# A change to a kernel

A Trainium2 kernel in Tile. Each change is traced through the code before it is run; then its result is given, and at the end why.

## The inputs

From the reference program:

~~~python
D_MODEL = 1024
BATCH = 1
SEQ = 2048
DEPTH = 1
CONV_CH = D_MODEL // 4
CONV_GROUPS = 4
CONV_WIDTH = 31
RET_VDIM = 64
RET_KDIM = RET_VDIM // 2
RET_HEADS = (3 * D_MODEL // 8) // RET_VDIM
RET_CHUNK = 128
ATT_HDIM = 64
ATT_HEADS = (3 * D_MODEL // 8) // ATT_HDIM
DILATED_BRANCHES = ((128, 1), (512, 4), (2048, 16))
ATT_BLOCK = 128
N_BUCKETS = 32
MAX_DISTANCE = 2048
D_FF = 4 * D_MODEL
EPS = 1e-6
ROPE_BASE = 10000.0
NEG_INF = -1e30
RET_W = RET_HEADS * RET_VDIM
ATT_W = ATT_HEADS * ATT_HDIM
MIX_W = CONV_CH + RET_W + ATT_W
IN_SIZES = (2 * CONV_CH, RET_HEADS * RET_KDIM, RET_HEADS * RET_KDIM, RET_W, RET_W, ATT_W, ATT_W, ATT_W)
IN_W = sum(IN_SIZES)
IN_SPLITS = [sum(IN_SIZES[:i + 1]) for i in range(len(IN_SIZES) - 1)]
kernel_name = "hybrid_conv_retention_dilated_attn"
F32 = jnp.float32
_drawn_inputs = setup_inputs
def setup_inputs(seed: int = 0) -> dict:
    key = jax.random.key(seed)
    ks = jax.random.split(key, 15)
    nrm = lambda k, shape: jax.random.normal(k, shape, F32)
    return {
        "x": nrm(ks[0], (BATCH, SEQ, D_MODEL)),
        "norm1_g": 1.0 + 0.02 * nrm(ks[1], (DEPTH, D_MODEL)),
        "w_in": nrm(ks[2], (DEPTH, D_MODEL, IN_W)) * D_MODEL ** -0.5,
        "conv_w": nrm(ks[3], (DEPTH, CONV_WIDTH, CONV_CH)) * CONV_WIDTH ** -0.5,
        "conv_b": 0.02 * nrm(ks[4], (DEPTH, CONV_CH)),
        "conv_g": 1.0 + 0.02 * nrm(ks[5], (DEPTH, CONV_CH)),
        "ret_g": 1.0 + 0.02 * nrm(ks[6], (DEPTH, RET_W)),
        "q_g": 1.0 + 0.02 * nrm(ks[7], (DEPTH, ATT_HDIM)),
        "k_g": 1.0 + 0.02 * nrm(ks[8], (DEPTH, ATT_HDIM)),
        "w_out": nrm(ks[9], (DEPTH, MIX_W, D_MODEL)) * MIX_W ** -0.5,
        "norm2_g": 1.0 + 0.02 * nrm(ks[10], (DEPTH, D_MODEL)),
        "w_ff1": nrm(ks[11], (DEPTH, D_MODEL, D_FF)) * D_MODEL ** -0.5,
        "w_ff2": nrm(ks[12], (DEPTH, D_FF, D_MODEL)) * D_FF ** -0.5,
        "rel_bias": 0.1 * nrm(ks[13], (N_BUCKETS, ATT_HEADS)),
    }
def setup_inputs(seed=0):
    import zlib
    import numpy as np
    out = dict(_drawn_inputs(seed))
    spreads = {}
    factors = {'norm1_g': 3.174,
     'conv_b': 19.315,
     'conv_g': 60.84,
     'ret_g': 7.328,
     'q_g': 8.0,
     'k_g': 8.0,
     'norm2_g': 10.65,
     'rel_bias': 23.417}
    for name, (base, spread) in spreads.items():
        noise = np.random.default_rng([zlib.crc32(name.encode()), seed]).standard_normal(out[name].shape)
        drawn = base * np.exp(spread * noise) if base else spread * noise
        out[name] = __import__('jax').numpy.asarray(drawn.astype(out[name].dtype))
    for name, factor in factors.items():
        out[name] = (out[name] * factor).astype(out[name].dtype)
    return out
~~~

## The kernel

This version passes the check below. Parts that the changes do not touch are left out, as marked.

~~~python
import math
from contextlib import ExitStack, nullcontext
import numpy as np
import concourse.bass as bass
from concourse import mybir
from concourse._compat import with_exitstack
F32 = mybir.dt.float32
F32R = mybir.dt.float32r
I32 = mybir.dt.int32
AF = mybir.ActivationFunctionType
ALU = mybir.AluOpType
AX = mybir.AxisListType
PSUM = bass.MemoryType.PSUM
DRAM = bass.MemoryType.DRAM
P = 128
D = 1024
KT = D // P
S = 2048
NT = S // P
# ... lines 20 to 23 left out
HEADS = 6
W3 = 384
# ... lines 26 to 28 left out
TW = 384
HALF = 1024
GAP = 2
B3 = 6
MW = 1
LATE = 2
AHEAD = 2
WB = 6
UNITS = 24
LAST = 8
# ... lines 39 to 45 stand in the diff
    const = ctx.enter_context(tc.tile_pool(name="const", bufs=1))
    small = ctx.enter_context(tc.tile_pool(name="small", bufs=4))
    dram = ctx.enter_context(tc.tile_pool(name="dram", bufs=1, space=DRAM))
    qkT_d = [[dram.tile([P, 2, CH], F32, name=f"qkT_d{p}_{c}") for c in range(4)] for p in range(3)]
    v_d = dram.tile([S, W3], F32, name="v_d")
# ... lines 51 to 56 stand in the diff
              [dram.tile([P, 1, CH], F32, name=f"hid_d{h}_{j}_3")] for j in range(NP)] for h in range(2)]
    w2s_d = [[dram.tile([P, 2, CH], F32, name=f"w2s_d{j}_{n}") for n in range(2)] for j in range(NP)]
    def load_const(src, shape, name):
        t = const.tile(shape, F32, name=name)
        nc.sync.dma_start(out=t[:], in_=src)
        return t
    ones = const.tile([P, 1], F32, name="ones")
    nc.vector.memset(ones[:], 1.0)
    g1t = load_const(g1, [P, KT], "g1t")
    rstd = const.tile([P, NT], F32, name="rstd")
    rhalf = const.tile([P, NT], F32, name="rhalf")
    power = const.tile([P, 1], F32, name="power")
# ... lines 69 to 71 left out
    def bc(ap, shape, axis):
        return ap.unsqueeze(axis).to_broadcast(shape)
    psA = ctx.enter_context(tc.tile_pool(name="psA", bufs=2, space=PSUM))
    consA = ctx.enter_context(tc.tile_pool(name="consA", bufs=1))
    stage = ctx.enter_context(tc.tile_pool(name="stage", bufs=3))
# ... lines 77 to 86 left out
    def load_a(src, shape, name, pool=consA):
        t = pool.tile(shape, F32, name=name)
        nc.sync.dma_start(out=t[:], in_=src)
        return t
    w_load = [None]
    def split_weights(c0, n, pool, tag):
        hi, lo = [], []
        for k0 in range(0, KT, 2):
            raw = stage.tile([P, 2, 512], F32, tag="raw", name=f"wraw{c0}_{k0}")
            load = nc.sync.dma_start(out=raw[:, :, :n],
                                     in_=w_in[k0 * P:(k0 + 2) * P, c0:c0 + n].rearrange("(u p) c -> p u c", p=P))
            for u in range(2):
                k = k0 + u
                a = pool.tile([P, n], F32R, tag=tag, name=f"whi{c0}_{k}")
                b = pool.tile([P, n], F32R, tag=tag, name=f"wlo{c0}_{k}")
                nc.scalar.activation(out=a[:], in_=raw[:, u, :n], func=AF.Copy, scale=g1t[:, k:k + 1])
                nc.vector.scalar_tensor_tensor(out=b[:], in0=raw[:, u, :n], scalar=g1t[:, k:k + 1],
                                               in1=a[:].bitcast(F32), op0=ALU.mult, op1=ALU.subtract)
                hi.append(a)
                lo.append(b)
# ... lines 107 to 120 stand in the diff
        with behind_weights():
            nc.sync.dma_start(out=xn[:], in_=x[i * P:(i + 1) * P, :])
        return xn
    def split_x(xs, n=KT):
        hh = hp.tile([P, KT, P], F32R, tag="h", name="hh")
        hl = hp.tile([P, KT, P], F32R, tag="h", name="hl")
        for k in range(0, KT, n):
            ks = slice(k, k + n)
            nc.scalar.activation(out=hh[:, ks], in_=xs[:, ks], func=AF.Copy)
            nc.vector.tensor_tensor(out=hl[:, ks], in0=xs[:, ks], in1=hh[:, ks].bitcast(F32), op=ALU.subtract)
        return hh, hl
    def gemm(ps, hs, ws):
        hh, hl = hs
        wh, wl = ws
        for k in range(KT):
            for m, (a, b) in enumerate(((hh, wh), (hh, wl), (hl, wh))):
                nc.tensor.matmul(ps, a[:, k, :], b[k][:], start=(k == 0 and m == 0), stop=(k == KT - 1 and m == 2))
    def bias_bands(b):
        bands = stage.tile([33, TW], F32, tag="raw", name="bands")
        nc.sync.dma_start(out=bands[:], in_=bands_c[:, b, :])
        for h0 in range(0, HEADS, 2):
            bt = stage.tile([P, 2, TW], F32, tag="raw", name="bt")
            for u in range(2):
                pb = psA.tile([P, 512], F32, tag="c", name="pb", bufs=1)
                nc.tensor.matmul(pb[:, :TW], rb[:, h0 + u:h0 + u + 1].to_broadcast([33, P]), bands[:],
                                 start=True, stop=True)
                nc.scalar.activation(out=bt[:, u, :], in_=pb[:, :TW], func=AF.Copy)
            for u in range(2):
# ... lines 149 to 156 stand in the diff
    ident = load_const(ident_c, [P, P], "ident")
    g2t = load_const(g2, [P, KT], "g2t")
    xn_first.append(load_xn(1))
    w_ret = [split_weights(512 + g * W3, W3, wp, "w") for g in range(3)]
    cwt = load_a(conv_w, [P, 2, TAPS], "cwt", cv1)
    cbt = load_a(conv_b, [P, 2], "cbt", cv1)
    cgh = load_a(conv_g, [P, 2], "cgh", cv1)
    nc.vector.tensor_scalar(out=cgh[:], in0=cgh[:], scalar1=0.5, scalar2=None, op0=ALU.mult)
    grp = load_a(groups_c[:, 0:2], [P, 2], "grp", cv1)
    rb = cv1.tile([33, HEADS], F32, name="rb")
# ... lines 167 to 169 left out
    gq = load_a(qk_g[0], [P, 64], "gq")
    gk = load_a(qk_g[1], [P, 64], "gk")
    nc.vector.scalar_tensor_tensor(out=gq[:], in0=gq[:], scalar=-0.125, in1=gk[:],
                                   op0=ALU.mult, op1=ALU.mult)
    decay = load_a(decay_c, [P, 4, HEADS], "decay", cv1)
    causal = load_a(causal_c, [P, P], "causal", cv1)
    blocks4 = load_a(groups_c[:, 2:6], [P, 4], "blocks4", cv1)
    retg = load_a(ret_g, [P, W3], "retg", cv1)
    st8 = cv1.tile([P, 2, 64], F32, name="st8")
    nc.vector.memset(st8[:], 0.0)
    def conv_chunk(c):
        cbuf = cbufs[c]
        accs = [cv1.tile([P, CH], F32, tag=f"acc{j}", name=f"acc{j}")[:] for j in range(2)]
        for w in range(TAPS):
            for j in range(2):
                src = cbuf[:, j, w:w + CH]
                if w == 0:
                    nc.vector.tensor_scalar(out=accs[j], in0=src, scalar1=cwt[:, j, 0:1],
                                            scalar2=cbt[:, j:j + 1], op0=ALU.mult, op1=ALU.add)
                else:
                    nc.vector.scalar_tensor_tensor(out=accs[j], in0=src, scalar=cwt[:, j, w:w + 1],
                                                   in1=accs[j], op0=ALU.mult, op1=ALU.add)
            if w % 2 == 1:
                yield
        for _ in range(2):
            yield
        pm = psA.tile([P, 512], F32, tag="c", name="pm", bufs=1)
# ... lines 197 to 203 left out
        nc.vector.tensor_scalar(out=ms[:], in0=pm[:, 0:16], scalar1=EPS, scalar2=None, op0=ALU.add)
        rc = small.tile([P, 16], F32, tag="rc", name="rc", bufs=2)
        rsqrt(rc[:], ms[:], 16)
        for _ in range(2):
            yield
        for j in range(2):
            pr = psA.tile([P, 512], F32, tag="c", name="pr", bufs=1)
# ... lines 211 to 221 left out
            nc.vector.scalar_tensor_tensor(out=th, in0=th, scalar=1.0, in1=hn,
                                           op0=ALU.add, op1=ALU.mult)
            nc.sync.dma_start(out=mix_d[j][c // 2][:, (c % 2) * CH:(c % 2 + 1) * CH], in_=th)
        yield
    def conv_part(i):
        hs = hq[i]
# ... lines 228 to 230 left out
        nc.vector.tensor_scalar(out=ms[:], in0=ms[:], scalar1=1.0 / D, scalar2=EPS, op0=ALU.mult, op1=ALU.add)
        rsqrt(rstd[:, i:i + 1], ms[:], 1)
        nc.vector.tensor_scalar(out=rhalf[:, i:i + 1], in0=rstd[:, i:i + 1], scalar1=0.5, scalar2=None,
                                op0=ALU.mult)
        ps = psA.tile([P, 512], F32, tag="mm", name="ps")
        gemm(ps[:], hs, w_conv)
        aa = cvp.tile([P, CONV], F32, tag="aa", name="aa")
        nc.scalar.activation(out=aa[:], in_=ps[:, 0:CONV], func=AF.Copy, scale=rhalf[:, i:i + 1])
        th = cvp.tile([P, CONV], F32, tag="th", name="th")
        nc.scalar.activation(out=th[:], in_=ps[:, CONV:2 * CONV], func=AF.Tanh, scale=rhalf[:, i:i + 1])
        last[0] = nc.vector.scalar_tensor_tensor(out=aa[:], in0=th[:], scalar=1.0, in1=aa[:],
                                       op0=ALU.add, op1=ALU.mult)
        yield
        pt = psA.tile([P, 512], F32, tag="pt", name="ptc")
        for j in range(2):
            nc.tensor.transpose(pt[:, j * P:(j + 1) * P], aa[:, j * P:(j + 1) * P], ident[:])
# ... lines 247 to 259 left out
    def retain(i):
# ... lines 261 to 264 left out
        ps = psA.tile([P, 512], F32, tag="mm", name="ps")
        gemm(ps[:, :W3], hs, w_ret[0])
        raw = rp.tile([P, W3], F32, tag="raw", name="rraw")
# ... lines 268 to 280 left out
        ps = psA.tile([P, 512], F32, tag="mm", name="ps")
# ... lines 282 to 287 left out
        ps = psA.tile([P, 512], F32, tag="mm", name="ps")
# ... lines 289 to 296 left out
        pt = psA.tile([P, 512], F32, tag="pt", name="ptr")
# ... lines 298 to 304 left out
        for h in range(HEADS):
            n, c = (P, 0) if h < 4 else (64, 2 * P)
            nc.scalar.activation(out=qm[0:n, h, :], in_=pt[0:n, c:c + P], func=AF.Copy,
                                 scale=blocks4[0:n, h % 4:h % 4 + 1])
# ... lines 309 to 314 left out
        for a, (h0, h1, n) in enumerate(((0, 4, P), (4, 6, 64))):
            sp = psA.tile([P, 512], F32, tag="s", name="rsp")
# ... lines 317 to 356 left out
        ro = rp.tile([P, W3], F32, tag="ro", name="ro", bufs=1)
        last[0] = nc.vector.tensor_tensor(out=ro[:].rearrange("p (h d) -> p h d", h=HEADS),
                                in0=po[:, :W3].rearrange("p (h d) -> p h d", h=HEADS),
                                in1=bc(rr[:], [P, HEADS, 64], 2), op=ALU.mult)
        nc.gpsimd.tensor_tensor(out=ro[:], in0=ro[:], in1=sg[:], op=ALU.mult)
        yield
        pt = psA.tile([P, 512], F32, tag="pt", name="ptr2")
        for p in range(3):
            nc.tensor.transpose(pt[:, p * P:(p + 1) * P], ro[:, p * P:(p + 1) * P], ident[:])
        rm = rp.tile([P, 3, P], F32, tag="rm", name="rm", bufs=1)
        nc.scalar.activation(out=rm[:], in_=pt[:, :W3].rearrange("p (a t) -> p a t", a=3), func=AF.Copy)
# ... lines 368 to 370 left out
        yield
    conv_work = []
    last = [None]
    todo = []
    def some_conv(n):
        while n and conv_work:
            with tc.issue_after(last[0].ins):
                if next(conv_work[0], "end") == "end":
                    conv_work.pop(0)
                else:
                    n -= 1
    conv_of = [conv_part(i) for i in range(NT)]
    ret_of = [retain(i) for i in range(NT)]
    def go(g, taps=0):
        next(g, None)
        some_conv(taps)
    prefetch(0, 4)
    prefetch(1)
# ... lines 389 to 396 left out
    prefetch(2)
    for n in (0, 0, 0, 1):
        go(ret_of[n])
    for i in range(2, NT - 2):
# ... lines 401 to 408 left out
        prefetch(i + 1)
# ... lines 410 to 415 left out
    E2, E1, E0 = ret_of[NT - 3:]
    c1, c0 = conv_of[NT - 2:]
    w_att = []
    def att_weights(g):
        w_att.append(split_weights(1664 + g * W3, W3, wp, "w"))
    prefetch(NT - 1)
    go(c1)
    go(E2)
    go(c0, 1)
# ... lines 425 to 427 left out
    go(c0)
# ... lines 429 to 440 left out
    go(E1)
    go(E0)
    second = ExitStack()
    qkp = second.enter_context(tc.tile_pool(name="qkp", bufs=2, reuse_waits="tile"))
    def att_part(i):
        hs = hq[i]
        qk = []
        ss = small.tile([P, 2 * HEADS], F32, tag="ssq", name="ssq")
        for s in range(2):
# ... lines 450 to 456 stand in the diff
                                    in_=sq[:].rearrange("p (h d) -> p h d", h=HEADS), axis=AX.X, op=ALU.add)
            qk.append(raw)
            yield
        ms = small.tile([P, 12], F32, tag="ms12", name="ms12")
        nc.vector.tensor_scalar(out=ms[:], in0=ss[:], scalar1=1.0 / 64, scalar2=EPS,
                                op0=ALU.mult, op1=ALU.add)
        rq = small.tile([P, 12], F32, tag="rq", name="rq")
        rsqrt(rq[:], ms[:], 12)
        for s in range(2):
            v3 = qk[s][:].rearrange("p (h d) -> p h d", h=HEADS)
            nc.vector.tensor_tensor(out=v3, in0=v3, in1=bc(rq[:, s * HEADS:(s + 1) * HEADS], [P, HEADS, 64], 2),
                                    op=ALU.mult)
            if s == 0:
                nc.vector.tensor_tensor(out=v3, in0=v3, in1=bc(gq[:], [P, HEADS, 64], 1), op=ALU.mult)
# ... lines 471 to 477 stand in the diff
            pt = psA.tile([P, 512], F32, tag="pt", name="ptq")
            for p in range(3):
                nc.tensor.transpose(pt[:, p * P:(p + 1) * P], qk[s][:, p * P:(p + 1) * P], ident[:])
            tt = qkp.tile([P, 3, P], F32, tag="tt", name="tt")
            nc.scalar.activation(out=tt[:], in_=pt[:, :W3].rearrange("p (a t) -> p a t", a=3), func=AF.Copy)
# ... lines 483 to 497 stand in the diff
    go(att_of[0])
    go(att_of[1], 1)
    first.close()
    stk = ExitStack()
    skp = stk.enter_context(tc.tile_pool(name="skp", bufs=1, side="right", reuse_waits="tile"))
    qs = [skp.tile([P, S], F32R, name=f"qs{h}") for h in range(2)]
    khi = [skp.tile([P, S], F32R, name=f"khi{h}") for h in range(2)]
    klo = [skp.tile([P, S], F32R, name=f"klo{h}") for h in range(2)]
    tabp = stk.enter_context(tc.tile_pool(name="tabp", bufs=1, side="right", reuse_waits="tile"))
# ... lines 507 to 516 stand in the diff
        cs = slice(c * CH, (c + 1) * CH)
        for h in range(2):
            raw = stage.tile([P, 2, CH], F32, tag="raw", name="qkraw")
            for u in range(2):
                nc.sync.dma_start(out=raw[u * 64:(u + 1) * 64], in_=qkT_d[p][c][h * 64:(h + 1) * 64])
            def parts(h=h, raw=raw):
                with tc.issue_after(last[0].ins):
                    nc.vector.tensor_copy(out=qs[h][:, cs], in_=raw[:, 0, :])
                    nc.vector.tensor_copy(out=khi[h][:, cs], in_=raw[:, 1, :])
                nc.gpsimd.tensor_tensor(out=qs[h][64:P, cs], in0=raw[64:P, 0, :],
                                        in1=qs[h][64:P, cs].bitcast(F32), op=ALU.subtract)
                nc.gpsimd.tensor_tensor(out=klo[h][:, cs], in0=raw[:, 1, :], in1=khi[h][:, cs].bitcast(F32),
                                        op=ALU.subtract)
            if wait:
                todo.append([wait, parts])
            else:
                parts()
    go(att_of[0])
    for i in range(2, NT):
# ... lines 536 to 546 stand in the diff
    some_conv(100)
    second.close()
    proj.close()
    att = ExitStack()
    lp = att.enter_context(tc.tile_pool(name="lp", bufs=4, side="right", reuse_waits="tile"))
    vp = att.enter_context(tc.tile_pool(name="vp", bufs=4, side="right", reuse_waits="tile"))
    actp = ctx.enter_context(tc.tile_pool(name="actp", bufs=8, reuse_waits="tile"))
    wcp = ctx.enter_context(tc.tile_pool(name="wcp", bufs=WB, reuse_waits="tile"))
    late = ExitStack()
    otp = late.enter_context(tc.tile_pool(name="otp", bufs=2, reuse_waits="tile"))
    cp = late.enter_context(tc.tile_pool(name="cp", bufs=2, reuse_waits="tile"))
    sel = cp.tile([12, 3, P], F32R, tag="sel", name="sel", bufs=1)
    selw = stage.tile([12, 3, P], F32, tag="raw", name="selw")
    nc.sync.dma_start(out=selw[:], in_=sel_c)
    nc.gpsimd.tensor_copy(out=sel[:], in_=selw[:])
    def halves(raw, u, on_pool=False):
        nc.scalar.activation(out=u[:, 0, :], in_=raw, func=AF.Copy)
        sub = nc.gpsimd if on_pool else nc.vector
        sub.tensor_tensor(out=u[:, 1, :], in0=raw, in1=u[:, 0, :].bitcast(F32), op=ALU.subtract)
    def load_mix(k, H, c, pool, wait=0):
        u = pool.tile([P, 2, CH], F32R, tag="act", name=f"mix{k}")
        raw = stage.tile([P, CH], F32, tag="raw", name="mixraw")
# ... lines 569 to 572 left out
        if wait:
            todo.append([wait, behind])
        else:
            halves(raw[:], u)
        return u
    def load_wout(d):
        raw = stage.tile([P, KT, P], F32, tag="raw", name="woraw")
        nc.sync.dma_start(out=raw[:], in_=w_out[d])
        hi = wcp.tile([P, KT, P], F32R, tag="w", name="wohi")
        lo = wcp.tile([P, KT, P], F32R, tag="w", name="wolo")
        nc.scalar.activation(out=hi[:], in_=raw[:], func=AF.Copy)
        nc.vector.tensor_tensor(out=lo[:], in0=raw[:], in1=hi[:].bitcast(F32), op=ALU.subtract)
# ... lines 585 to 592 stand in the diff
        par = turn[0] % 2
        lts = {}
        if one:
            sps = [psA.tile([P, 512], F32, tag=("s", "mm")[par], name="sp")] * 2
        else:
            sps = [psA.tile([P, 512], F32, tag=("s", "mm")[h], name="sp") for h in range(2)]
        for h in range(2):
            sp = sps[h]
# ... lines 601 to 608 stand in the diff
            for u, (qsl, ksl, keys) in enumerate(blocks):
                c0, n = o + u * step, len(keys) * P
                lt = lp.tile([P, 256], F32, tag="lt", name="lt", bufs=14)
                last[0] = nc.vector.tensor_tensor_reduce(out=lt[:, :n], in0=sp[:, c0:c0 + n], in1=tab[:, h, w - n:w],
                                               scale=1.0, scalar=3.0e38, op0=ALU.add, op1=ALU.min,
                                               accum_out=mls[u][:, h:h + 1])
                last_exp[0] = nc.scalar.activation(out=lt[:, :n], in_=lt[:, :n], func=AF.Exp, scale=-1.0,
                                     bias=mls[u][:, h:h + 1], accum_out=mls[u][:, 2 + h:3 + h])
                lts[h, u] = lt
        yield
        if one:
            pts = [psA.tile([P, 512], F32, tag="pt", name="pt")] * 2
        else:
            pts = [psA.tile([P, 512], F32, tag="pt", name="pt") for _ in blocks]
        st = lp.tile([P, 8, P], F32, tag="st", name="st", bufs=2)
        place, users = {}, {}
        for u, (qsl, ksl, keys) in enumerate(blocks):
            nk = len(keys)
            for h in range(2):
                for c, kv in enumerate(keys):
# ... lines 629 to 631 left out
                    if h == 0:
                        users.setdefault(kv, []).append((u, c))
        for u, (qsl, ksl, keys) in enumerate(blocks):
            if u == 0 or not one:
                n = 4 if one else 2 * len(keys)
                src = pts[u][:, :n * P].rearrange("p (a q) -> p a q", q=P)
                if par if one else u == 0:
                    nc.scalar.activation(out=st[:, 4 * u:4 * u + n, :], in_=src, func=AF.Copy)
                else:
                    nc.vector.tensor_copy(out=st[:, 4 * u:4 * u + n, :], in_=src)
        yield
        po = psA.tile([P, 512], F32, tag=("o", "c")[par], name="po", bufs=1)
        order = sorted(users, key=lambda kv: -len(users[kv]))
        for i, kv in enumerate(order):
            use = users[kv]
            u0, n = use[0][0], len(use)
            for h in range(2):
                a = [place[u, h, c] for u, c in use]
                mv = st[:, a[0], :] if n == 1 else st[:, a[0]:a[1] + 1:a[1] - a[0], :]
                nc.tensor.matmul(po[h * 64:(h + 1) * 64, u0 * P:(u0 + n) * P],
# ... lines 652 to 657 stand in the diff
            nc.scalar.activation(out=dst, in_=pv, func=AF.Copy)
        yield
    def combine(p, g, oT):
        ml = cp.tile([P, 4, 3, 4], F32, tag="ml", name="mlq")
        nc.sync.dma_start(out=ml[:], in_=ml_d[p][g * CH:(g + 1) * CH].rearrange("(n k) b c -> k n b c", k=P))
        yield
        nm = ml[:, :, :, 0:2]
        mn = small.tile([P, 4, 2], F32, tag="mn", name="mn")
        nc.vector.tensor_reduce(out=mn[:], in_=nm.rearrange("p n b h -> p n h b"), axis=AX.X, op=ALU.min)
        e = small.tile([P, 4, 3, 2], F32, tag="e", name="e")
        for b in range(3):
            nc.vector.tensor_tensor(out=e[:, :, b, :], in0=mn[:], in1=nm[:, :, b, :], op=ALU.subtract)
        nc.scalar.activation(out=e[:], in_=e[:], func=AF.Exp)
        se = small.tile([P, 4, 3, 2], F32, tag="se", name="se")
        nc.vector.tensor_tensor(out=se[:], in0=e[:], in1=ml[:, :, :, 2:4], op=ALU.mult)
        den = small.tile([P, 4, 2], F32, tag="den", name="den")
        nc.vector.tensor_reduce(out=den[:], in_=se[:].rearrange("p n b h -> p n h b"), axis=AX.X, op=ALU.add)
# ... lines 675 to 677 left out
        whl = cp.tile([P, 4, 2, 6], F32R, tag="whl", name="whl")
        e6 = e[:].rearrange("p n b h -> p n (b h)")
        nc.scalar.activation(out=whl[:, :, 0, :], in_=e6, func=AF.Copy)
        nc.vector.tensor_tensor(out=whl[:, :, 1, :], in0=e6, in1=whl[:, :, 0, :].bitcast(F32), op=ALU.subtract)
        yield
        pt = psA.tile([P, 512], F32, tag="pt", name="ptw") if att_open else bank("ptw")
        for n in range(4):
            nc.tensor.transpose(pt[0:12, n * P:(n + 1) * P],
                                whl[:, n, :, :].bitcast(F32).rearrange("p a w -> p (a w)"), ident[:])
        wT = cp.tile([12, CH], F32R, tag="wT", name="wT", bufs=1)
        nc.scalar.activation(out=wT[:], in_=pt[0:12, :], func=AF.Copy)
        for b in range(3):
            pw = psA.tile([P, 512], F32, tag=("o", "c")[b % 2], name="pw", bufs=1) if att_open else bank("pw")
            nc.tensor.matmul(pw[:], sel[:, b, :], wT[:], start=True, stop=True)
# ... lines 692 to 698 stand in the diff
            x[0] -= 1
        due = [x for x in todo if x[0] <= 0]
        todo[:] = [x for x in todo if x[0] > 0]
        for x in due:
            x[1]()
    def add_combine(delay, p, g, oT, gap=GAP):
        c = combine(p, g, oT)
# ... lines 706 to 712 stand in the diff
        if u:
            next(u)
            flight.append(u)
        if head:
# ... lines 717 to 725 stand in the diff
        ml16 = cp.tile([P, 16, 4], F32, tag="ml16", name="ml16")
        v16t = [None]
# ... lines 728 to 760 stand in the diff
            half, nl = n // 8, n % 8
            vt = vp.tile([P, 4, P], F32, tag="v", name="v1")
            nc.sync.dma_start(out=vt[:, :n + 2 - n0, :], in_=v1[:, n0:n + 2, :])
# ... lines 764 to 776 stand in the diff
            return [oT[g // 2][0][:, cs], oT[g // 2][1][:, cs], oT16[:, g * CH:(g + 1) * CH]]
        if p:
            todo.append([1, lambda: build(p, 2)])
            todo.append([4, lambda: build(p, 3)])
        else:
            build(0, 3, B3)
        ml4 = [cp.tile([P, 2, 4, 4], F32, tag="ml4", name="ml4") for _ in range(2)]
        ml1 = [cp.tile([P, 8, 4], F32, tag="ml1", name="ml1") for _ in range(2)]
        for r in range(4):
# ... lines 786 to 788 left out
        for r0 in range(0, 16, 2):
            branch16(r0)
        add_combine(4 if p < 2 else 3, p, 0, quarter(0), GAP if p < 2 else 1)
        add_combine(6 if p < 2 else 5, p, 1, quarter(1), GAP if p < 2 else 1)
        if p < 2:
            todo.append([3, lambda: build(p + 1, 0)])
# ... lines 795 to 803 left out
    def bank(name):
        turn[0] += 1
        tag = ("mm", "s", "pt", "o", "mm", "s", "pt", "c")[turn[0] % 8]
        return psA.tile([P, CH], F32, tag=tag, name=name, bufs=1 if tag in "oc" else 2)
    att_open = True
    mix0, wout0 = [], []
    def ahead(k, d):
        if k is not None:
            mix0.append(load_mix(k, 0, 0, actp, MW))
        if d is not None:
            wout0.append(load_wout(d))
    for p in range(3):
        if p == 2:
            for k in range(7):
                todo.append([8 + 2 * k, lambda k=k: ahead(k, None)])
            todo.append([21, lambda: ahead(None, 0)])
# ... lines 820 to 826 stand in the diff
    att.close()
    stk.close()
    ur = ctx.enter_context(tc.tile_pool(name="ur", bufs=UNITS, side="right", reuse_waits="tile"))
    tp = ctx.enter_context(tc.tile_pool(name="tp", bufs=2, side="right", reuse_waits="tile"))
    ul = None
    def unit4(pool, tag, name, dt=F32R):
        return pool.tile([P, 2, CH], dt, tag=tag, name=name)
    def mm3(ps, w, act, first, last, more=False):
        for m, (a, b) in enumerate(((0, 0), (0, 1), (1, 0))):
            nc.tensor.matmul(ps, w[a], act[b], start=(first and m == 0), stop=(last and m == 2),
                             skip_group_check=more)
    hl = lambda u, cs=slice(None): (u[:, 0, cs], u[:, 1, cs])
    rn = const.tile([P, NT], F32, name="rn")
# ... lines 840 to 844 left out
    def norm_sums(H, c):
        ssum = ssums.pop((H, c))
# ... lines 847 to 850 left out
        nc.vector.tensor_scalar(out=ms[:], in0=pm[:, 0:4], scalar1=1.0 / D, scalar2=EPS,
                                op0=ALU.mult, op1=ALU.add)
# ... lines 853 to 862 left out
    def norm_rows(H, c):
        r = tp.tile([P, CH], F32, tag="ssum", name="rows")
        nc.scalar.activation(out=r[:], in_=rows_of(H, c)[:], func=AF.Copy)
        return r
    def normalise(H, c):
        pr = rows[c] if H else rows_of(H, c)
        for k in range(KT):
# ... lines 870 to 880 left out
    def act_sums(H, kp):
        lo, hi = x1[H, kp], x1[H, kp + 4]
        tt(nc.vector, lo[:, 0, :], lo[:, 1, :], lo[:, 0, :], ALU.subtract)
        t = ur.tile([P, CH], F32, tag="u", name="t2")
        tt(nc.vector, t[:], hi[:, 1, :], lo[:, 0, :], ALU.subtract)
        op_b("T2", kp, t[:])
        tt(nc.vector, lo[:, 1, :], hi[:, 1, :], lo[:, 1, :], ALU.subtract)
# ... lines 888 to 893 left out
    def load_mixed(H, c, k, pool):
        u = unit4(pool, "act" if pool is actp else "u", f"mix{k}")
        raw = stage.tile([P, CH], F32, tag="raw", name="mixraw")
# ... lines 897 to 899 left out
    def out_chunk(H, c, mix, steps):
        cs = slice(c * CH, (c + 1) * CH)
        for d in range(KT):
# ... lines 903 to 905 left out
            else:
                xt = ul.tile([P, CH], F32, tag="v", name="x1")
                nc.sync.dma_start(out=xt[:], in_=xT[d * P:(d + 1) * P, HALF + c * CH:HALF + (c + 1) * CH])
                xt = xt[:]
            ps = bank("psc")
            for k in range(KT):
                mm3(ps[:], (wo[0][:, k, :], wo[1][:, k, :]), hl(mix[k]), k == 0, k == KT - 1)
            tt(nc.vector, xt, xt, ps[:], ALU.add)
# ... lines 914 to 923 left out
    def open_late():
# ... lines 925 to 927 left out
        return ctx.enter_context(tc.tile_pool(name="ul", bufs=LAST, reuse_waits="tile"))
# ... lines 929 to 958 left out
    for H in range(2):
        def load_w1(f):
            raw = stage.tile([P, 2, CH], F32, tag="raw", name="w1raw")
# ... lines 962 to 1043 left out
        def load_acc():
            for d in range(KT):
                t = unit4(ul, "v", f"acc{d}", F32)
                nc.sync.dma_start(out=t[:], in_=x1_d[H][d][:].rearrange("p (c t) -> p c t", c=2))
                acc.append(t)
        def source(name, j):
# ... lines 1050 to 1052 left out
            n, u = {"S2": (0, 0), "S3": (0, 1), "S4": (1, 0), "S1": (1, 1)}[name] if name[0] == "S" else \
                {"B11": (0, 0), "T3": (0, 1), "B21": (1, 0), "B22": (1, 1), "T1": (2, 0), "T2": (2, 1),
                 "T4": (3, 0)}[name]
            return (w2s_d[j] if name[0] == "S" else hid_d[H][j])[n][:, u, :]
        def banks(tags):
            return [psA.tile([P, CH], F32, tag=t, name="pso", bufs=1 if t in "oc" else 2) for t in tags]
        def load_next():
            for d in range(KT):
# ... lines 1061 to 1070 left out
        zb = banks(("pt", "pt", "o", "c"))
        for n, (an, bn, chain, dh, c, done) in enumerate((
# ... lines 1073 to 1075 left out
            if n == 3:
                zb = banks(("pt", "pt", "o", "c"))
            ps = zb if chain else sb
            fresh = n in (0, 1, 3)
            for j in range(NP):
                pool, tag = (stage, "raw") if n == 0 and j < 7 else (ur, "u")
# ... lines 1082 to 1087 left out
                for d in range(4):
                    mm3(ps[d][:], hl(ua, slice(d * P, (d + 1) * P)), hl(ub), fresh and j == 0, j == NP - 1, not fresh)
                if (n, j) in steps:
                    steps[n, j]()
            for d in range(4):
                t = acc[dh + d][:, c, :]
                tt(nc.vector, t, t, ps[d][:], ALU.add)
                if done:
                    nc.sync.dma_start(out=outT[(dh + d) * P:(dh + d + 1) * P,
                                               H * HALF + c * CH:H * HALF + (c + 1) * CH], in_=t)
        if H == 0:
            right_ops(1, ("T3", "T1", "T4", "B22"))
def _shape_constants():
    ident = np.eye(P, dtype=np.float32)
    bands = np.zeros((33, 3, TW), np.float32)
    c = np.arange(TW)
    dist = 255 - c
    valid = (dist >= 0) & (dist <= P)
    for b, dil in enumerate(DILS):
        n = np.clip(dist, 0, P) * dil
        nf = np.maximum(n, 1).astype(np.float32)
        large = 16 + (np.log(nf / np.float32(16)) / np.float32(math.log(128)) * np.float32(16)).astype(np.int32)
        bucket = np.where(n < 16, n, np.minimum(large, 31))
# ... lines 1111 to 1113 left out
    inv = (1.0 / (np.float32(10000.0) ** np.linspace(0, 1, 16, dtype=np.float32))).astype(np.float32)
    ang = (np.arange(S, dtype=np.float32)[:, None] * inv[None, :]).astype(np.float64)
    cos, sin = np.repeat(np.cos(ang), 2, axis=1), np.repeat(np.sin(ang), 2, axis=1)
    sin[:, 0::2] *= -1.0
    ks = 32.0 ** -0.5
    rope = np.stack([np.stack([cos, cos * ks], 1), np.stack([sin, sin * ks], 1)], 1).astype(np.float32)
    lg = np.log(1.0 - 2.0 ** (-5.0 - np.arange(HEADS)))
    j = np.arange(P)[:, None] + 1.0
    decay = np.zeros((P, 4, HEADS), np.float32)
    decay[:, 0] = np.exp(-lg * j)
    decay[:, 1] = np.exp(lg * j)
    decay[:, 2] = np.exp(2 * lg * j) / 64.0
    for p in range(P):
        decay[p, 3, 0] = np.exp(lg[p // 32] * P)
        if p < 64:
            decay[p, 3, 1] = np.exp(lg[4 + p // 32] * P)
    causal = np.triu(np.ones((P, P), np.float32))
    groups = np.zeros((P, 6), np.float32)
    groups[np.arange(P), 2 + np.arange(P) // 32] = 1.0
    groups[:64, 0] = 1.0 / 64
    groups[64:, 1] = 1.0 / 64
    sel = np.zeros((12, 3, P), np.float32)
    for b in range(3):
        for h in range(2):
            sel[[2 * b + h, 6 + 2 * b + h], b, h * 64:(h + 1) * 64] = 1.0
    return ident, bands, rope, decay, causal, groups, sel
def _layout(x, norm1_g, w_in, conv_w, conv_b, conv_g, ret_g, q_g, k_g, w_out, norm2_g, w_ff1, w_ff2, rel_bias):
# ... lines 1141 to 1146 stand in the diff
    a["conv_w"] = conv_w[0].T.reshape(2, P, TAPS).transpose(1, 0, 2)
    a["conv_b"] = conv_b[0].reshape(2, P).T
    a["conv_g"] = conv_g[0].reshape(2, P).T
    a["ret_g"] = np.broadcast_to(ret_g[0][None], (P, W3))
    a["qk_g"] = np.broadcast_to(np.stack([q_g[0], k_g[0]])[:, None], (2, P, 64))
    a["w_out"] = w_out[0].reshape(KT, P, KT, P).transpose(2, 1, 0, 3)
    a["w_ff1"] = w_ff1[0].reshape(KT, P, NF, P).transpose(2, 1, 0, 3)
    a["w_ff2"] = w_ff2[0]
    a["rel_bias"] = rel_bias
# ... lines 1156 to 1158 left out
    return {k: np.ascontiguousarray(v) for k, v in a.items()}
def kernel(**inputs):
# ... lines 1161 to 1164 left out
    arrays = _layout(**{k: np.asarray(v) for k, v in inputs.items()})
    args = [nc.dram_tensor(n, v.shape, mybir.dt.from_np(v.dtype), kind="ExternalInput").ap()
            for n, v in arrays.items()]
    out = nc.dram_tensor("outT", (D, S), F32, kind="ExternalOutput").ap()
    with tile.TileContext(nc, schedule_with_timeline_sim=True) as tc:
        kernel_body(tc, *args, out)
    r = run_bass_kernel_spmd(nc, [arrays], core_ids=[0])
    return np.ascontiguousarray(r.results[0]["outT"].T)[None]
~~~

## The check

Each version is built for the chip and then run in the instruction-level simulator with its race detector on. The run must end, and the outputs must be finite and agree with the reference within bounds. A version can fail by a data race, a semaphore race, a deadlock, NaN or inf, wrong values, a read of memory that it has not written, or a refusal by the build. The simulator fills memory that was never written with NaN and refuses most reads of bytes that still belong to an earlier tile. Tile gives a tile its slot at its first write; tiles of one tag take their slots in the order in which the code first writes them, while other ready work may be reordered; a deadlock over slots is found when the kernel is built. The race detector takes semaphore waits and drains, with what follows from them, as order. Queue order serves between TensorE's matmuls and transposes, except in the row-tile case below; on another engine it does not order a compute instruction's write after an earlier compute instruction's read, whatever the distance. It also counts as data races, when nothing orders them, two engines on one PSUM bank and 32-partition quadrant, reads included; two matmuls from different row tiles of one tiling mode into one bank and quadrant; and two Pool instructions in which different Q7 cores both read or both write the same 16 partitions, the cores being counted from each operand's start partition. A wait on an engine's compute instruction covers its earlier compute instructions. Most reads of SBUF or PSUM bytes last written under another tensor's name are refused, padding included.

## Change 1, to the kernel above

~~~diff
--- before.py
+++ after.py
@@ -39,7 +39,7 @@
 FIRST = 2
 CH = 512
 @with_exitstack
-def kernel_body(ctx, tc, x, xT, w_in, g1, g2, conv_w, conv_b, conv_g, ret_g, qk_g,
+def kernel_body(ctx, tc, x, xT, xP, perm_c, w_in, g1, g2, conv_w, conv_b, conv_g, ret_g, qk_g,
                              w_out, w_ff1, w_ff2, rel_bias, ident_c, bands_c, rope_c, decay_c,
                              causal_c, groups_c, sel_c, outT):
     nc = tc.nc
@@ -51,6 +51,7 @@
     ml_d = [dram.tile([S, 3, 4], F32, name=f"ml_d{p}") for p in range(3)]
     mix_d = [[dram.tile([P, HALF], F32, name=f"mix_d{k}_{h}") for h in range(2)] for k in range(KT)]
     band_d = dram.tile([HEADS * 3, P * TW], F32, name="band_d")
+    tab_d = [[dram.tile([P, 2 * P], F32, name=f"tab_d{b}_{h}") for h in range(HEADS)] for b in range(2)]
     x1_d = [[dram.tile([P, HALF], F32, name=f"x1_d{h}_{d}") for d in range(KT)] for h in range(2)]
     NP = NF // 2
     hid_d = [[[dram.tile([P, 2, CH], F32, name=f"hid_d{h}_{j}_{n}") for n in range(3)] +
@@ -107,14 +108,14 @@
         if c0 > 0:
             w_load[0] = load
         return hi, lo
-    xsrc = xT.rearrange("(k p) t -> p k t", p=P)
+    xsrc = [xT.rearrange("(k p) t -> p k t", p=P), xP.rearrange("(k p) t -> p k t", p=P)]
     def behind_weights():
         return tc.issue_after(w_load[0].ins) if w_load[0] else nullcontext()
-    def load_x(i, n=KT):
+    def load_x(i, n=KT, s=0):
         xs = xp.tile([P, KT, P], F32, tag="xs", name="xs")
         with behind_weights():
             for k in range(0, KT, n):
-                nc.sync.dma_start(out=xs[:, k:k + n, :], in_=xsrc[:, k:k + n, P * i:P * (i + 1)])
+                nc.sync.dma_start(out=xs[:, k:k + n, :], in_=xsrc[s][:, k:k + n, P * i:P * (i + 1)])
         return xs
     def load_xn(i):
         xn = cvp.tile([P, D], F32, tag="xn", name="xn", bufs=1)
@@ -149,8 +150,8 @@
                 nc.sync.dma_start(out=band_d[(h0 + u) * 3 + b].rearrange("(q w) -> q w", w=TW), in_=bt[:, u, :])
     x_first = [load_x(0, 4)]
     hq = {}
-    def prefetch(i, n=KT):
-        hq[i] = split_x(x_first.pop(0) if x_first else load_x(i), n)
+    def prefetch(i, n=KT, s=0):
+        hq[i] = split_x(x_first.pop(0) if x_first else load_x(i, KT, s), n)
     w_conv = split_weights(0, 2 * CONV, cvw, "cw")
     xn_first = [load_xn(0)]
     x_first.append(load_x(1))
@@ -450,7 +451,7 @@
             ps = psA.tile([P, 512], F32, tag="mm", name="ps")
             gemm(ps[:, :W3], hs, w_att[s])
             raw = qkp.tile([P, W3], F32, tag="raw", name="raw", bufs=4)
-            nc.scalar.activation(out=raw[:], in_=ps[:, :W3], func=AF.Copy, scale=rstd[:, i:i + 1])
+            nc.scalar.activation(out=raw[:], in_=ps[:, :W3], func=AF.Copy, scale=rstd_p[:, i:i + 1])
             sq = qkp.tile([P, W3], F32, tag="sqq", name="sqq")
             nc.scalar.activation(out=sq[:], in_=raw[:], func=AF.Square)
             nc.vector.tensor_reduce(out=ss[:, s * HEADS:(s + 1) * HEADS],
@@ -471,7 +472,7 @@
         ps = psA.tile([P, 512], F32, tag="mm", name="ps")
         gemm(ps[:, :W3], hs, w_att[2])
         vt = qkp.tile([P, W3], F32, tag="vt", name="vt")
-        nc.scalar.activation(out=vt[:], in_=ps[:, :W3], func=AF.Copy, scale=rstd[:, i:i + 1])
+        nc.scalar.activation(out=vt[:], in_=ps[:, :W3], func=AF.Copy, scale=rstd_p[:, i:i + 1])
         nc.sync.dma_start(out=v_d[i * P:(i + 1) * P, :], in_=vt[:])
         yield
         for s in range(2):
@@ -483,15 +484,21 @@
             for p in range(3):
                 nc.sync.dma_start(out=qkT_d[p][i // 4][:, s, (i % 4) * P:(i % 4 + 1) * P], in_=tt[:, p, :])
         yield
+    perm = stage.tile([P, P], F32, tag="raw", name="perm")
+    nc.sync.dma_start(out=perm[:], in_=perm_c)
+    pp = psA.tile([P, 512], F32, tag="pt", name="pp")
+    nc.tensor.matmul(pp[:, 0:NT], perm[:], rstd[:], start=True, stop=True)
+    rstd_p = const.tile([P, NT], F32, name="rstd_p")
+    nc.scalar.activation(out=rstd_p[:], in_=pp[:, 0:NT], func=AF.Copy)
     att_of = [att_part(i) for i in range(NT)]
-    prefetch(0)
-    prefetch(1)
+    prefetch(0, KT, 1)
+    prefetch(1, KT, 1)
     go(att_of[0])
     go(E0)
     go(E1)
     go(att_of[1])
     go(E0)
-    prefetch(2)
+    prefetch(2, KT, 1)
     go(att_of[0])
     go(att_of[1], 1)
     go(E0)
@@ -507,10 +514,32 @@
     def band_table(p, b, full):
         w = 2 * P if full else P
         t = tabp.tile([P, 2, w], F32, tag=f"tab{b}", name="tab")
+        raw = stage.tile([P, 2, w], F32, tag="raw", name="tabraw") if b < 2 else t
+        n, m = ((16, 4), (4, 4), (1, P))[b]
         for h in range(2):
             src = band_d[(2 * p + h) * 3 + b][127:127 + P * (TW - 1)].rearrange("(q w) -> q w", w=TW - 1)
-            nc.sync.dma_start(out=t[:, h, :], in_=src[:, 2 * P - w:2 * P])
+            src = src[:, 2 * P - w:2 * P]
+            if b < 2:
+                src = tab_d[b][2 * p + h]
+            nc.sync.dma_start(out=raw[:, h, :], in_=src[:])
+            if b < 2:
+                nc.gpsimd.tensor_copy(out=t[:, h, :].rearrange("p (e y x) -> p e x y", y=n, x=m),
+                                      in_=raw[:, h, :].rearrange("p (e x y) -> p e x y", y=n, x=m))
         return t
+    def order_tables():
+        for b in range(2):
+            n, m = ((16, 4), (4, 4))[b]
+            for h in range(HEADS):
+                src = band_d[h * 3 + b][127:127 + P * (TW - 1)].rearrange("(q w) -> q w", w=TW - 1)[:, 0:2 * P]
+                to = tab_d[b][h][:]
+                if b == 0:
+                    for e in range(0, P, n * m):
+                        nc.sync.dma_start(out=to[e:e + n * m].rearrange("(y x) w -> x y w", y=n),
+                                          in_=src[e:e + n * m].rearrange("(x y) w -> x y w", y=n))
+                else:
+                    for y in range(n):
+                        nc.sync.dma_start(out=to.rearrange("(e y x) w -> y e x w", y=n, x=m)[y],
+                                          in_=src.rearrange("(e x y) w -> y e x w", y=n, x=m)[y])
     def load_tables(p):
         return [band_table(p, b, b < 2) for b in range(3)]
     def build(p, c, wait=0):
@@ -536,11 +565,13 @@
         go(att_of[i], 1)
         go(att_of[i - 1])
         if i + 1 < NT:
-            prefetch(i + 1)
+            prefetch(i + 1, KT, 1)
         go(att_of[i], 1)
         go(att_of[i])
         if i % 4 == 1 and i > 4:
             build(0, i // 4 - 1)
+        if i == 4:
+            order_tables()
         if i == 8:
             tabs = load_tables(0)
     go(att_of[NT - 1])
@@ -585,8 +616,13 @@
         return hi, lo
     turn = [0]
     last_exp = [None]
-    def attend(tab, blocks, vt, mls, dst):
+    def attend(tab, blocks, vt, mls, dst, qview=None):
         w = tab.shape[2]
+        if qview:
+            qt = [lp.tile([P, 2, P], F32R, tag="qt", name="qt", bufs=4) for _ in range(2)]
+            for h in range(2):
+                nc.gpsimd.tensor_copy(out=qt[h][:].rearrange("p u (x b) -> p u x b", b=4), in_=qview(qs[h]))
+        yield
         one = all(len(v) == 1 for _, _, v in blocks)
         step = P if one else 256
         turn[0] += 1
@@ -601,8 +637,9 @@
             o = h * 256 if one else 0
             for u, (qsl, ksl, keys) in enumerate(blocks):
                 c0, n = o + u * step, len(keys) * P
-                nc.tensor.matmul(sp[:, c0:c0 + n], qs[h][:, qsl], khi[h][:, ksl], start=True, stop=False)
-                nc.tensor.matmul(sp[:, c0:c0 + n], qs[h][:, qsl], klo[h][:, ksl], start=False, stop=True)
+                q = qt[h][:, u, :] if qview else qsl(qs[h])
+                nc.tensor.matmul(sp[:, c0:c0 + n], q, ksl(khi[h]), start=True, stop=False)
+                nc.tensor.matmul(sp[:, c0:c0 + n], q, ksl(klo[h]), start=False, stop=True)
         for h in range(2):
             sp = sps[h]
             o = h * 256 if one else 0
@@ -652,6 +689,8 @@
                                  vt[:, kv, h * 64:(h + 1) * 64], mv,
                                  start=(one or i == 0), stop=(one or i == len(order) - 1))
         pv = po[:, 0:2 * P].rearrange("p (u q) -> p u q", u=2)
+        if len(dst.shape) == 4:
+            pv = pv.rearrange("p u (x b) -> p u x b", b=4)
         if one:
             nc.vector.tensor_copy(out=dst, in_=pv)
         else:
@@ -692,7 +731,11 @@
             nc.vector.tensor_tensor(out=oT[b], in0=oT[b], in1=pw[:], op=ALU.mult)
         mo = cp.tile([P, CH], F32, tag="mo", name="mo")
         nc.gpsimd.tensor_tensor(out=mo[:], in0=oT[0], in1=oT[1], op=ALU.add)
-        nc.gpsimd.tensor_tensor(out=mo[:], in0=mo[:], in1=oT[2], op=ALU.add)
+        view = lambda t: t.rearrange("p (a r b) -> p a b r", r=16, b=4)
+        mn = cp.tile([P, CH], F32, tag="mo", name="mn")
+        nc.gpsimd.tensor_tensor(out=mn[:].rearrange("p (a b r) -> p a b r", b=4, r=16), in0=view(mo[:]),
+                                in1=view(oT[2]), op=ALU.add)
+        mo = mn
         nc.sync.dma_start(out=mix_d[5 + p][g // 2][:, (g % 2) * CH:(g % 2 + 1) * CH], in_=mo[:])
     def tick():
         for x in todo:
@@ -706,7 +749,15 @@
         for n in range(3):
             todo.append([delay + n * gap, lambda: next(c, None)])
     flight = []
+    pending = []
     def unit(u):
+        if u:
+            next(u)
+            pending.append(u)
+            if len(pending) == 1:
+                return
+        advance(pending.pop(0) if pending else None)
+    def advance(u):
         head = flight.pop(0) if u is None or len(flight) == AHEAD else None
         if head:
             next(head)
@@ -717,9 +768,11 @@
             next(head)
     def attention(p):
         pc = slice(p * P, (p + 1) * P)
+        if pending:
+            unit(None)
         tab1, tab4, tab16 = load_tables(p) if p else tabs
-        v16 = v_d[:, pc].rearrange("(k r) c -> k r c", r=16)
-        v4 = v_d[:, pc].rearrange("(m k r) c -> r k m c", k=P, r=4)
+        v16 = v_d[:, pc].rearrange("(a r b) c -> b a r c", r=16, b=4)
+        v4 = v_d[:, pc].rearrange("(m x r b) c -> r b x m c", x=32, r=4, b=4)
         v1 = v_d[:, pc].rearrange("(n k) c -> k n c", k=P)
         oT16 = otp.tile([P, S], F32, tag="o16", name="oT16", bufs=1)
         oT = [[otp.tile([P, HALF], F32, tag=f"o{b}", name=f"oT{b}") for b in range(2)] for _ in range(2)]
@@ -728,33 +781,42 @@
         def branch16(r0):
             if r0 % 4 == 0:
                 v16t[0] = vp.tile([P, 4, P], F32, tag="v", name="v16")
-                nc.sync.dma_start(out=v16t[0][:], in_=v16[:, r0:r0 + 4, :])
+                for b in range(4):
+                    nc.sync.dma_start(out=v16t[0][b::4], in_=v16[b][:, r0:r0 + 4, :])
+            view = lambda t: t[:].rearrange("p (a r b) -> p r a b", r=16, b=4)[:, r0:r0 + 2]
             blocks = []
             for r in (r0, r0 + 1):
-                sl = slice(r, r + 16 * P - 15, 16)
+                sl = lambda t, r=r: t[:].rearrange("p (a r b) -> p r a b", r=16, b=4)[:, r]
                 blocks.append((sl, sl, [r % 4]))
             unit(attend(tab16, blocks, v16t[0], [ml16[:, r, :] for r in (r0, r0 + 1)],
-                        oT16[:].rearrange("p (q r) -> p r q", r=16)[:, r0:r0 + 2, :]))
+                        view(oT16), view))
             if r0 == 14:
-                nc.sync.dma_start(out=ml_d[p][:, 2, :].rearrange("(k r) c -> k r c", r=16), in_=ml16[:])
+                dst = ml_d[p][:, 2, :].rearrange("(a r b) c -> b a r c", r=16, b=4)
+                todo.append([2, lambda: [nc.sync.dma_start(out=dst[b], in_=ml16[b::4]) for b in range(4)]])
             tick()
         def branch4(half, r, ml):
             m0 = 2 * half
             lo0 = max(m0 - 1, 0)
             vt = vp.tile([P, 4, P], F32, tag="v", name="v4")
-            nc.sync.dma_start(out=vt[:, :m0 + 2 - lo0, :], in_=v4[r][:, lo0:m0 + 2, :])
+            for b in range(4):
+                nc.sync.dma_start(out=vt[b::4, :m0 + 2 - lo0, :], in_=v4[r][b][:, lo0:m0 + 2, :])
+            tview = lambda t, m=0: t[:].rearrange("p (m x r b) -> p m r x b", r=4, b=4, x=32)[:, m:m + 2, r]
             blocks = []
             for m in (m0, m0 + 1):
                 lo = max(m - 1, 0)
-                q0 = 512 * m + r
-                blocks.append((slice(q0, q0 + 4 * P - 3, 4), slice(512 * lo + r, q0 + 4 * P - 3, 4),
+                view = lambda t, m0, m1: (t[:, 512 * m0:512 * (m1 + 1)]
+                                          .rearrange("p (x r b) -> p r x b", r=4, b=4)[:, r])
+                blocks.append((lambda t, m=m: view(t, m, m), lambda t, lo=lo, m=m: view(t, lo, m),
                                list(range(lo - lo0, m + 1 - lo0))))
             unit(attend(tab4, blocks, vt, [ml[:, m, r, :] for m in range(2)],
-                        oT[half][1][:].rearrange("p (m q r) -> p m r q", r=4, q=P)[:, :, r, :]))
+                        tview(oT[half][1]), lambda t: tview(t, m0)))
             if r == 3:
-                for m in range(2):
-                    nc.sync.dma_start(out=ml_d[p][(m0 + m) * CH:(m0 + m + 1) * CH, 1, :]
-                                      .rearrange("(k r) c -> k r c", r=4), in_=ml[:, m])
+                def store():
+                    for m in range(2):
+                        dst = ml_d[p][(m0 + m) * CH:(m0 + m + 1) * CH, 1, :].rearrange("(x r b) c -> b x r c", r=4, b=4)
+                        for b in range(4):
+                            nc.sync.dma_start(out=dst[b], in_=ml[b::4, m])
+                todo.append([2, store])
             tick()
         def branch1(n, ml):
             n0 = max(n - 1, 0)
@@ -764,13 +826,14 @@
             blocks = []
             for nn in (n, n + 1):
                 lo = max(nn - 1, 0)
-                blocks.append((slice(nn * P, (nn + 1) * P), slice(lo * P, (nn + 1) * P),
+                blocks.append((lambda t, nn=nn: t[:, nn * P:(nn + 1) * P],
+                               lambda t, lo=lo, nn=nn: t[:, lo * P:(nn + 1) * P],
                                list(range(lo - n0, nn + 1 - n0))))
             unit(attend(tab1, blocks, vt, [ml[:, nl + u, :] for u in range(2)],
                         oT[half][0][:, nl * P:(nl + 2) * P].rearrange("p (u q) -> p u q", u=2)))
             if nl == 6:
-                nc.sync.dma_start(out=ml_d[p][half * HALF:(half + 1) * HALF, 0, :]
-                                  .rearrange("(n k) c -> k n c", k=P), in_=ml[:])
+                todo.append([2, lambda: nc.sync.dma_start(
+                    out=ml_d[p][half * HALF:(half + 1) * HALF, 0, :].rearrange("(n k) c -> k n c", k=P), in_=ml[:])])
             tick()
         def quarter(g):
             cs = slice(g % 2 * CH, (g % 2 + 1) * CH)
@@ -820,7 +883,7 @@
             todo.append([23, lambda: ahead(None, 1)])
             todo.append([28, lambda: ahead(None, 2)])
         attention(p)
-    while flight:
+    while flight or pending:
         unit(None)
         tick()
     att_open = False
@@ -1141,6 +1204,9 @@
     a = {}
     a["x"] = x[0]
     a["xT"] = x[0].T
+    order = np.arange(S).reshape(-1, 4, 16).transpose(0, 2, 1).reshape(-1)
+    a["xP"] = x[0].T[:, order]
+    a["perm_c"] = np.eye(P, dtype=np.float32)[:, order[:P]]
     a["w_in"] = w_in[0]
     a["g1"] = norm1_g[0].reshape(KT, P).T
     a["g2"] = norm2_g[0].reshape(KT, P).T
~~~

### Trace

1. Hunks in order.
 - Signature and `_layout`: adds `xP` and `perm_c`.
 - `tab_d`: 12 DRAM tiles of [128, 256].
 - `load_x`/`prefetch`: a source selector `s`.
 - `att_part`: scales by `rstd_p`.
 - New `perm`/`pp`/`rstd_p` block: stage tag "raw", PSUM tag "pt", const.
 - `band_table`/`order_tables`: permuted tables, Pool copies.
 - `attend`: tag "qt" bufs=4, an extra `yield`, callable slices, 4-D `dst`.
 - `combine`: tile `mn`, tag "mo".
 - `unit`/`advance`/`pending`: one more pipeline step.
 - `branch16/4/1`: new views, four-way DMAs, `ml` stores moved into `todo`.
 - Final loop: also drains `pending`.

2. Argument order. `_layout` inserts x, xT, xP, perm_c, w_in; the signature lists them the same way. `order` puts token 64a+16b+r at position 64a+4r+b. 128 is a multiple of 64, so each 128-block permutes alike. Conv and retention were prefetched with s=0.

3. `rstd_p`. `perm_c[k,j]` is 1 when k = order[j], so `pp[j,i]` = rstd[order[j], i], matching the 128-column block i of `xP`. Are all 16 columns of `rstd` written before this read? `go(c0)` stands earlier, and a conv part writes its column in its first section. `rstd_p` is written before `att_of` starts. The operands are SBUF to PSUM on TensorE, then ScalarE reads PSUM: legal.

4. Tables, b=1 (dilation 4). Position 16x+4r+b with x=4a+x' holds class index 16a+4b+x', while the operand order is 16a+4x'+b. The copy writes column (e y x) from (e x y) with y=x=4: out 16e+4y+x takes in 16e+4x+y, which agrees with y=x', x=b. Rows use the same rule through `to.rearrange("(e y x) w -> y e x w")`, shapes [8,4,256] on both sides. For b=0, y=16, x=4: row 4y+x takes row 16x+y, again the permutation. For b=2 the index is 4a+b in natural order, so the table stays plain.

5. Is `band_d` complete when `order_tables` runs at i=4? Its writer uses `rb` from `cv1`, set up much earlier; the calling lines are left out. The read span ends at 127+128*383 = 49151 of 49152. `load_tables(0)` reads `tab_d` at i=8, after all its writes; 2*64 rows for b=0 and 4*32 for b=1 cover 128.

6. Views. branch16: `view(qs[h])` is [128,2,32,4] and `qt` rearranged is the same. Keys `sl(khi)` are [128,32,4], 128 columns; output and moving operands of different rank already occur with `mv`. branch4: for m=3, lo=2, positions 1024..2047 give [128,64,4], 256 keys. `tview(oT[half][1])` has 1024 columns, so m counts 2; `qs` has 4, sliced m0:m0+2. V rows land by `vt[b::4]` from [32,nm,128], partition 4x+b, the same order as the keys; four DMAs fill all partitions. A DMA's partitions are taken from dim 0, where the step sits.

7. "qt" slots. u1 writes two, u2 writes two, then `advance(u1)` reads the first pair; u3 reuses it after that read in code order. Four slots suffice. Pool only touches SBUF here. The `qs[64:P]` subtraction uses cores counted from 64, whereas the copy starts at 0: could a core read another core's bytes early? The Trainium skill's GPSIMD page says consecutive Pool instructions are no barrier between cores and a semaphore wait is needed. The dependency is an ordinary read after write on `qs`, and semaphores for tracked dependencies are generated automatically.

8. "v" slots, bufs=4. `unit(k)` calls `advance(k-1)`, which pops k-3 when the flight holds k-3 and k-2. When vt k is first written, units k-3 to k are live: four tiles, exactly fitting. After a flush, flight is [k-2,k-1], unit k only pends, and vt k+1 makes k-2..k+1: four again. branch16 shares one tile between two units, so it needs fewer. There is no slot cycle.

9. "lt", "st" and PSUM: inside `advance` the sequence `next(head)`, `next(u)`, `next(head)` is as before, so those lifetimes keep their shape.

10. Tables at the next p have bufs=1: a score still to be written in code would keep the old table's slot, and the new table's first write would have to wait for it. `if pending: unit(None)` stands before `load_tables(p)` and issues the pending scores, so all `tab` readers precede the new first write. `tabraw` is consumed at once by the Pool copy.

11. Delayed scores against `build` overwriting `qs`. `build(p+1, 0)` fires three ticks later; the last branch16 scores issue at the next unit, and second-half units read from position 512 up (lo0=1; n0=7). `build(p,2)` comes after the flush. The line that schedules chunk 1 is left out; it cannot be checked.

12. `ml` stores. r0=14: appended at 2, its own tick leaves 1, the next unit issues the scores, then its tick stores. For the last unit of p, the flush or first final-loop pass issues the scores before that tick. A combine appended later follows the store in `due`. `ml16[b::4]` [32,16,4] matches `dst[b]`; `ml[b::4, m]` [32,4,4] also.

13. Combine reading `oT`. The r0=14 unit finishes at the third following unit call, before tick 3; the multiply comes at tick 4+2*2=8, or 3+2=5 for p=2. In the final loop, passes finish L-2, L-1, L: three ticks. The delays for g=2,3 are left out, but a multiply comes at least two gaps after the first stage.

14. `mn`: `view` (a r b) to (a b r), [128,8,4,16] on all operands, three free dims, written out of place into token order for `mix_d`. "mo" already had two slots. The earlier `mn` is no longer needed by then.

15. Space: "qt" adds 4*1024 B, `rstd_p` little; the total cannot be formed from printed lines.

16. Weighing. No printed line yields a fault. The riskiest new access is the held-back score read of `tab` and `qs` across heads, closed by `if pending: unit(None)`. What remains open is the unseen chunk-1 build and the 4 KiB of space. The forecast is a pass.

Verdict before the run: it passes the check (chance of passing: 77 in 100).

### Result

The version passed the check. It also gave the right result on a Trainium2 chip.

## Why change 1 passed

A near version read memory that it had not written, or went out of bounds:

~~~text
RuntimeError: Attempt to read data for sbuf tensor ml4_6601 (id: 832) accessed memory that's potentially conflicting with
  - whi1664_2_4010 (line 101, id: 500)
~~~

From that version to this one:

~~~diff
--- before.py
+++ after.py
@@ -793,6 +793,5 @@
             if r0 == 14:
                 dst = ml_d[p][:, 2, :].rearrange("(a r b) c -> b a r c", r=16, b=4)
-                for b in range(4):
-                    nc.sync.dma_start(out=dst[b], in_=ml16[b::4])
+                todo.append([2, lambda: [nc.sync.dma_start(out=dst[b], in_=ml16[b::4]) for b in range(4)]])
             tick()
         def branch4(half, r, ml):
@@ -813,8 +812,10 @@
                         tview(oT[half][1]), lambda t: tview(t, m0)))
             if r == 3:
-                for m in range(2):
-                    dst = ml_d[p][(m0 + m) * CH:(m0 + m + 1) * CH, 1, :].rearrange("(x r b) c -> b x r c", r=4, b=4)
-                    for b in range(4):
-                        nc.sync.dma_start(out=dst[b], in_=ml[b::4, m])
+                def store():
+                    for m in range(2):
+                        dst = ml_d[p][(m0 + m) * CH:(m0 + m + 1) * CH, 1, :].rearrange("(x r b) c -> b x r c", r=4, b=4)
+                        for b in range(4):
+                            nc.sync.dma_start(out=dst[b], in_=ml[b::4, m])
+                todo.append([2, store])
             tick()
         def branch1(n, ml):
@@ -832,6 +833,6 @@
                         oT[half][0][:, nl * P:(nl + 2) * P].rearrange("p (u q) -> p u q", u=2)))
             if nl == 6:
-                nc.sync.dma_start(out=ml_d[p][half * HALF:(half + 1) * HALF, 0, :]
-                                  .rearrange("(n k) c -> k n c", k=P), in_=ml[:])
+                todo.append([2, lambda: nc.sync.dma_start(
+                    out=ml_d[p][half * HALF:(half + 1) * HALF, 0, :].rearrange("(n k) c -> k n c", k=P), in_=ml[:])])
             tick()
         def quarter(g):
~~~

The change delays each unit by one step. `unit` runs a new unit only to the first `yield` in `attend`, which writes no statistics, and parks it in `pending`. The scores, whose `accum_out=mls[u][:, h:h + 1]` fills `ml`, are issued at the next `unit` call. A store of `ml` written straight after `unit(...)` therefore comes, in code order, before the last columns are written.

The near version did that in all three branches. At `r == 3` only `r` 0 to 2 of `ml[:, m, r, :]` had been written, yet the DMA read `ml[b::4, m]` whole. Its message says so: `ml4` reads bytes that still conflict with `whi1664_2`, an earlier tile there. The message names only `ml4`; the same fault in `ml16` and `ml1` is likely, not run.

Here `todo.append([2, store])` moves the read. The branch's own `tick()` leaves 1; the next call reaches `next(u)` in `advance`, issuing the parked scores; the tick after that runs the store. For the last unit of a head pair, `if pending:` / `unit(None)` issues them, and at the end the `while flight or pending` loop does.

The deciding rule, a read only after the write in code order, comes from the code and the message.

The trace in hindsight. Step 12 decided it: it counted the delay of 2 as own tick, next unit's scores, then the store, exactly what separates this version from the near one. Step 16 instead named the held-back score read of `tab` and `qs` as riskiest; step 10 closes the `tab` part properly with `unit(None)`, and step 11 treats `qs`, with the chunk-1 build left open.



Steps 5, 11 and 13 left points to unprinted lines (the caller of `bias_bands`, the chunk-1 build, the delays of the later combines), and step 15 could not total the space. The pass shows that none of these fails the check, and the chip run gave the right result.

To carry over. When a generator pipeline gains a stage, recheck every statement outside the generator that reads its results, such as a store of statistics, and count calls and ticks until the writing stage has been issued, including the flush at the end.
